# A change to a kernel

A Trainium2 kernel in raw Bass. Each change is traced through the code before it is run; then its result is given, and at the end why.

## The inputs

From the reference program:

~~~python
D_MODEL = 1024
BATCH = 1
SEQ = 512
DEPTH = 2
DEC_BATCH = 8
DEC_SEQ = 4
PAST_LEN = 512
PAGE_SIZE = 128
N_A_LAYERS = DEPTH // 2
N_B_LAYERS = DEPTH - N_A_LAYERS
CHUNK = 128
E_A = 2 * D_MODEL
N_GROUPS_A = 8
GROUP_A = E_A // N_GROUPS_A
N_HEADS = 16
HEAD_DIM = 64
E_B = N_HEADS * HEAD_DIM
Q_BLOCK = 128
PLE_DIM = 256
SB_BIAS_INIT = -7.0
EPS = 1e-6
kernel_name = "yoco_gmlp_stickbreaking_step"
_drawn_inputs = setup_inputs
def setup_inputs(seed: int = 0) -> dict:
    key = jax.random.key(seed)
    ks = jax.random.split(key, 24)
    f32 = jnp.float32
    n_pages = PAST_LEN // PAGE_SIZE
    n_used = DEC_BATCH * n_pages
    n_pool = n_used + n_used // 4
    nrm = lambda k, shape, s: (jax.random.normal(k, shape, f32) * s).astype(f32)
    page_table = jax.random.permutation(ks[4], n_pool)[:n_used].reshape(DEC_BATCH, n_pages).astype(jnp.int32)
    return {
        "x_prompt": nrm(ks[0], (BATCH, SEQ, D_MODEL), 1.0),
        "x_sample": nrm(ks[1], (DEC_BATCH, DEC_SEQ, D_MODEL), 1.0),
        "cache_k": nrm(ks[2], (n_pool, PAGE_SIZE, N_HEADS, HEAD_DIM), 1.0),
        "cache_v": nrm(ks[3], (n_pool, PAGE_SIZE, N_HEADS, HEAD_DIM), 1.0),
        "page_table": page_table,
        "p_prompt": nrm(ks[5], (DEPTH, BATCH, SEQ, PLE_DIM), 1.0),
        "p_sample": nrm(ks[6], (DEPTH, DEC_BATCH, DEC_SEQ, PLE_DIM), 1.0),
        "g_norm": 1.0 + nrm(ks[7], (DEPTH, D_MODEL), 0.02),
        "w_in_a": nrm(ks[8], (N_A_LAYERS, D_MODEL, 3 * E_A), D_MODEL ** -0.5),
        "ln_v_g": 1.0 + nrm(ks[9], (N_A_LAYERS, E_A), 0.02),
        "ln_v_b": nrm(ks[10], (N_A_LAYERS, E_A), 0.02),
        "w_spatial": nrm(ks[11], (N_A_LAYERS, N_GROUPS_A, CHUNK, CHUNK), CHUNK ** -0.5),
        "b_spatial": nrm(ks[12], (N_A_LAYERS, N_GROUPS_A, CHUNK), 0.02),
        "w_out_a": nrm(ks[13], (N_A_LAYERS, E_A, D_MODEL), 0.5 * E_A ** -0.5),
        "g_kv": 1.0 + nrm(ks[14], (D_MODEL,), 0.02),
        "w_kv": nrm(ks[15], (D_MODEL, 2 * E_B), D_MODEL ** -0.5),
        "w_in_b": nrm(ks[16], (N_B_LAYERS, D_MODEL, 2 * E_B), D_MODEL ** -0.5),
        "w_out_b": nrm(ks[17], (N_B_LAYERS, E_B, D_MODEL), E_B ** -0.5),
        "b_sb": SB_BIAS_INIT + nrm(ks[22], (N_B_LAYERS, N_HEADS), 0.1),
        "w_ple": nrm(ks[18], (DEPTH, PLE_DIM, D_MODEL), 0.5 * PLE_DIM ** -0.5),
        "g_ple": 1.0 + nrm(ks[19], (DEPTH, D_MODEL), 0.02),
        "w_ple_gate": nrm(ks[20], (DEPTH, D_MODEL, D_MODEL), D_MODEL ** -0.5),
        "g_final": 1.0 + nrm(ks[21], (D_MODEL,), 0.02),
    }
def setup_inputs(seed=0):
    import zlib
    import numpy as np
    out = dict(_drawn_inputs(seed))
    spreads = {}
    factors = {'cache_k': 24.12,
     'g_norm': 2.781,
     'ln_v_g': 7.79,
     'ln_v_b': 7.985,
     'b_spatial': 8.0,
     'g_kv': 8.229,
     'b_sb': 64.0,
     'g_ple': 64.0,
     'g_final': 7.525,
     'cache_v': 8.0,
     'w_in_b': 8.0,
     'w_out_b': 8.0}
    for name, (base, spread) in spreads.items():
        noise = np.random.default_rng([zlib.crc32(name.encode()), seed]).standard_normal(out[name].shape)
        drawn = base * np.exp(spread * noise) if base else spread * noise
        out[name] = __import__('jax').numpy.asarray(drawn.astype(out[name].dtype))
    for name, factor in factors.items():
        out[name] = (out[name] * factor).astype(out[name].dtype)
    return out
~~~

## The kernel

This version passes the check below. Parts that the changes do not touch are left out, as marked.

~~~python
from contextlib import ExitStack, contextmanager
import concourse.bass as bass
from concourse import mybir
F32 = mybir.dt.float32
F32R = mybir.dt.float32r
BF16 = mybir.dt.bfloat16
I32 = mybir.dt.int32
ACT = mybir.ActivationFunctionType
ALU = mybir.AluOpType
P = 128
SLOTS = 4
AHEAD = 3
EPS = 1e-6
FAR = -1e30
class Count:
    def __init__(self, start=0):
        self.before, self.here, self.reg, self.per = start, 0, None, 0
    def now(self, ahead=0):
        n = self.before + self.here + ahead
        return n if self.reg is None else self.reg * self.per + n
    def step(self, n=1):
        self.here += n
    def slot(self, ring, ahead=0):
        assert self.per % ring == 0
        return (self.before + self.here + ahead) % ring
    def lap(self, ring, ahead=0):
        assert self.per % ring == 0
        n = (self.before + self.here + ahead) // ring
        return n if self.reg is None else self.reg * (self.per // ring) + n
@contextmanager
def repeat(eng, turns, *counts):
    with eng.Fori(0, turns) as i:
        for c, per in counts:
            c.before, c.here, c.reg, c.per = c.before + c.here, 0, i, per
        yield i
        for c, per in counts:
            assert c.here == per, (c.here, per)
    for c, per in counts:
        c.before, c.here, c.reg, c.per = c.before + per * turns, 0, None, 0
def build(nc, x_prompt, x_sample, cache_k, cache_v, page_table, p_prompt, p_sample, g_norm, w_in_a, ln_v_g,
          ln_v_b, w_spatial, b_spatial, w_out_a, g_kv, w_kv, w_in_b, w_out_b, b_sb, w_ple, g_ple, w_ple_gate,
          g_final, y_prompt, y_sample, k_prompt, v_prompt, k_sample, v_sample, chunk_v_sample):
    D = g_kv.shape[0]
    TP = x_prompt.shape[1]
    NB, NQ = x_sample.shape[0], x_sample.shape[1]
    NS = NB * NQ
    T = TP + NS
    TH = T // 2
    KT = D // P
    E_A = ln_v_g.shape[1]
    NG = w_spatial.shape[1]
    NH = b_sb.shape[1]
    DH = D // NH
    NP = NH // 2
# ... lines 55 to 57 left out
    PKT = PLE // P
    NPOOL = cache_k.shape[0]
    PAGES = page_table.shape[1]
    HALF = E_A // D
    SCALE = float(DH) ** -0.5
    HQ = NH * NQ
# ... lines 64 to 78 left out
    ck_v = cache_k.rearrange("g t h d -> g t (h d)")
    cv_v = cache_v.rearrange("g t h d -> g t (h d)")
    N_AV = E_A // P
# ... lines 82 to 86 left out
    END_B = END_PL0 + 4 * NP
    END_BO = END_B + KT
    END = END_BO + N_PL
    with ExitStack() as ctx:
        def sem(name):
            return ctx.enter_context(nc.semaphore(name))
        top = [nc.sbuf_base + (-nc.sbuf_base) % 32]
# ... lines 94 to 98 left out
        def place(name, shape, dt=F32, at=None):
            where = top[0] if at is None else at[0]
            t = nc.alloc_sbuf_tensor_at(name, shape, dt, offset=where)
            if at is None:
                top[0] += size(shape)
            else:
                at[0] += size(shape)
            return t
# ... lines 107 to 121 left out
        bias_row = place("bias_row", [HQ, 1])
        pages = place("pages", [1, NB * PAGES], I32)
# ... lines 124 to 133 left out
        g_ple_c = [col(KT), col(KT)]
        g_final_c = col(KT)
        ln_g_c = col(E_A // P)
        ln_b_c = col(E_A // P)
# ... lines 138 to 145 stand in the diff
        top[0] += 4 * size([P, KT, T])
        x1_base = at_x1[0]
        x0_base = at_x0[0]
        act_hi = [place("act_hi0", [P, KT, T], F32R, at_x0), None]
# ... lines 150 to 152 left out
        at = [x1_base]
# ... lines 154 to 158 left out
        assert at[0] <= at_x1[0]
        area = top[0]
        at = [area]
# ... lines 162 to 174 left out
        at = [area]
# ... lines 176 to 178 left out
        at = [area]
# ... lines 180 to 189 left out
        at = [area]
# ... lines 191 to 200 left out
        relz = place("relz", [P, 2, TP], F32, at)
        wts = place("wts", [P, 2, TP], F32, at)
        o_s = place("o_s", [P, TP], F32, at)
# ... lines 204 to 210 stand in the diff
        kts = place("kts", [P, NP, NS], F32, at_s)
        qts = place("qts", [P, NP, NS], F32, at_s)
        qts_hi = place("qts_hi", [P, NP, NS], F32R, at_s)
        qts_lo = place("qts_lo", [P, NP, NS], F32R, at_s)
        silu_s = place("silu_s", [P, NP, NS], F32, at_s)
        ks_nat = place("ks_nat", [NS, D], F32, at_s)
        vs_nat = place("vs_nat", [NS, D], F32, at_s)
        ends.append(at_s[0])
        sp_n = place("sp_n", [NS, NH, NS], F32, ats)
        qz_hi = place("qz_hi", [P, NP * QZ], F32R, ats)
        qz_lo = place("qz_lo", [P, NP * QZ], F32R, ats)
        new = [ats[0]]
        qbd = place("qbd", [P, NP, 2, NS], F32, ats)
        xs_n = place("xs_n", [NS, NH, NS], F32, ats)
        as_n = place("as_n", [NS, NH, NS], F32, ats)
        ws_n = place("ws_n", [NS, NH, NS], F32, ats)
        z_row = place("z_row", [HQ, PAGES * P], F32, new)
        sp_b = place("sp_b", [P, PAGES, HQ], F32, new)
        ws_b = place("ws_b", [P, PAGES, HQ], F32, new)
        o_row = place("o_row", [HQ, D], F32, new)
        assert new[0] <= ats[0] and PAGES * P == NH * NS
# ... lines 232 to 242 stand in the diff
        y_nat = place("y_nat", [P, TT, D], F32, at)
        ends.append(at[0])
        assert max(ends) <= nc.sbuf_usable_end, (max(ends), nc.sbuf_usable_end)
        sq_b = sq_a
        acc = [ctx.enter_context(nc.psum_tensor(f"acc{n}", [P, 2, 512], F32)) for n in range(2)]
        zb = [ctx.enter_context(nc.psum_tensor(f"zb{n}", [P, 512], F32)) for n in range(2)]
        ob = [ctx.enter_context(nc.psum_tensor(f"ob{n}", [P, 512], F32)) for n in range(2)]
        def wait_apart(eng, semaphore, value):
            if isinstance(value, int):
                if value > 0:
                    eng.wait_ge(semaphore, value)
                return
            value = eng.to_reg(value)
            eng.wait_ge(const_set, N_CONST)
            eng.wait_ge(semaphore, value)
# ... lines 258 to 271 left out
        lo_made = sem("lo_made")
        panel_done = sem("panel_done")
        turned = sem("turned")
# ... lines 275 to 298 left out
        kv_out = [sem(f"kv_out{b}") for b in range(2)]
# ... lines 300 to 308 left out
        act_step = sem("act_step")
# ... lines 310 to 314 left out
        o_full = sem("o_full")
        o_read = sem("o_read")
        sg_ready = sem("sg_ready")
# ... lines 318 to 324 stand in the diff
        kp_hi_made = sem("kp_hi_made")
        zrow_full = sem("zrow_full")
        zrow_read = sem("zrow_read")
        v_full = sem("v_full")
# ... lines 329 to 339 left out
        exps_done = sem("exps_done")
# ... lines 341 to 344 left out
        N_START = 1 + KT + 2
# ... lines 346 to 350 left out
        TURN_S = N_START + N_AV + 4 + PKT + KT + 2 * NP
        TURNS_B = KT // 2
# ... lines 353 to 363 left out
        def _(sp):
            panel = Count()
            def load(src):
                if panel.reg is None and panel.now() < SLOTS:
                    pass
                else:
                    sp.wait_ge(lo_made, panel.now(1 - SLOTS))
                s = panel.slot(SLOTS)
                sp.dma_start(raw[:, s, :, :], src).then_inc(raw_in[s], 16)
# ... lines 373 to 377 left out
            for src, n in ((g_norm[0], KT), (g_norm[1], KT), (g_kv, KT), (g_ple[0], KT), (g_ple[1], KT),
                           (g_final, KT), (ln_v_g[0], E_A // P), (ln_v_b[0], E_A // P)):
                sp.dma_start(params[r:r + n, :], src.rearrange("(r c) -> r c", c=P)).then_inc(params_in, 16)
# ... lines 381 to 390 left out
            sp.dma_start(pages[:, :], page_table.rearrange("(a b) g -> a (b g)", a=1)).then_inc(pages_in, 16)
# ... lines 392 to 421 left out
            def load_pair(i):
# ... lines 423 to 425 left out
                for k in range(2):
                    load(w_in_b_v[:, :, bass.ds(i * P + k * D, P)] if not isinstance(i, int) else
                         w_in_b_v[:, :, i * P + k * D:i * P + k * D + P])
            def store_pair(i, b):
                sp.wait_ge(acc_read, i * 6 + (ACC_B + 5 + 2))
                cs = bass.ds(i * P, P) if not isinstance(i, int) else slice(i * P, (i + 1) * P)
                sp.dma_start(kp_v[:, :, cs], k_nat[:, b, :, :]).then_inc(kv_out[b], 16)
                sp.dma_start(vp_v[:, :, cs], vb_nat[:, b, :, :]).then_inc(kv_out[b], 16)
            load_pair(0)
            load_pair(1)
            with repeat(sp, NP // 2 - 1, (panel, 8)) as m:
# ... lines 437 to 439 left out
            for n in range(AHEAD):
                load(w_out_b_v[:, :, n * P:(n + 1) * P])
            store_pair(NP - 2, 0)
            store_pair(NP - 1, 1)
# ... lines 444 to 477 stand in the diff
            for t in range(TT):
                sp.wait_ge(acc_read, ACC_Y + t + 1 + 2)
                if t < QB:
# ... lines 481 to 484 left out
            assert panel.now() == END
        @block.gpsimd
        def _(pool):
            panel, accs, sq_n, news, blk = Count(), Count(), Count(), Count(), Count()
# ... lines 489 to 506 left out
            pool.affine_select(out=rep[:, :, :], in_=rep[:, :, :], compare_op=ALU.not_equal, fill=1.0, base=0,
                               pattern=[[0, NB], [-1, NQ]], channel_multiplier=1).then_inc(const_set, 1)
            pool.affine_select(out=blockdiag[:, :, :], in_=blockdiag[:, :, :], compare_op=ALU.is_ge, fill=0.0,
                               base=0, pattern=[[-NQ, NB], [0, NQ]], channel_multiplier=1).then_inc(const_set, 1)
# ... lines 511 to 537 left out
            def scale(gain):
                s = panel.slot(SLOTS)
                pool.wait_ge(raw_in[s], panel.lap(SLOTS) * 16 + 16)
# ... lines 541 to 644 left out
            pool.wait_ge(o_lo, NP)
            pool.memset(qbd[:, :, :, :], 0.0).then_inc(qbd_set, 1)
            pool.wait_ge(qbd_set, 1)
            for e in range(2):
                r = slice(e * DH, (e + 1) * DH)
# ... lines 650 to 656 left out
            def queries(b):
                bq = slice(b * NQ, (b + 1) * NQ) if isinstance(b, int) else bass.ds(b * NQ, NQ)
                for n, (dst, src) in enumerate(((qz_hi, qts_hi), (qz_lo, qts_lo))):
                    wait_apart(pool, qz_set, b * 4 + 2 * n)
                    for e in range(2):
# ... lines 662 to 671 stand in the diff
                scale_next()
            embed()
        @block.scalar
        def _(act):
            panel, accs, news, roots = Count(), Count(), Count(), Count()
            def split_next():
                if panel.reg is None and panel.now() >= END:
# ... lines 679 to 682 left out
                nc.scalar.activation(w_hi[:, s, :, :], raw[:, s, :, :], ACT.Copy).then_inc(hi_made, 1)
                panel.step()
            def split_x(n, into, embedded=False):
# ... lines 686 to 691 left out
                nc.scalar.activation(act_hi[into][:, sl(n), :], h[:, sl(n), :], ACT.Copy).then_inc(x_hi, 1)
# ... lines 693 to 707 left out
            def split_p(layer):
                for kt in range(PKT):
                    accs.step()
                    act.wait_ge(acc_read, accs.now(2))
                    nc.scalar.activation(p_hi[:, kt, :], p_t[:, kt, :], ACT.Copy).then_inc(p_hi_made, 1)
                act.wait_ge(wp_in, 16 * (layer + 1))
                nc.scalar.activation(wp_hi[:, :, :], wp_raw[:, :, :], ACT.Copy).then_inc(wp_hi_made, 1)
# ... lines 715 to 735 left out
            def mix_tile(j, jy, k, last=False):
# ... lines 737 to 745 left out
                nc.scalar.activation(act_hi[1][:, bass.ds(jy, 1), :].rearrange("p a t -> p (a t)"), s_t[:, :],
                                     ACT.Copy).then_inc(x_hi, 1)
# ... lines 748 to 790 left out
            blk, wblk, opair, ah = Count(), Count(), Count(), Count()
            def logs(n, a):
# ... lines 793 to 797 left out
                nc.scalar.activation(z, zb[n % 2][:, 0:w], ACT.Abs, bias=bias_of(a, e)).then_inc(act_step, 1)
                ah.step()
                act.wait_ge(act_step, ah.now())
                nc.scalar.activation(z, z, ACT.Exp, scale=-1.0).then_inc(act_step, 1)
                ah.step()
                act.wait_ge(act_step, ah.now())
# ... lines 804 to 843 left out
            nc.scalar.activation(qts_hi[:, :, :], qts[:, :, :], ACT.Copy).then_inc(q_split, 1)
            pair_step(NP, 0, False, True, True)
            samp = Count()
            def logs_s(dst):
                ah.step()
                act.wait_ge(act_step, ah.now())
                nc.scalar.activation(dst, dst, ACT.Exp, scale=-1.0).then_inc(act_step, 1)
                ah.step()
                act.wait_ge(act_step, ah.now())
                nc.scalar.activation(dst, dst, ACT.Ln, bias=1.0).then_inc(logs_done, 1)
            tiles = Count(TURN_S)
            def split_keys(twos):
                for two in twos:
                    tiles.step()
                    wait_apart(act, turned, tiles.now())
                    nc.scalar.activation(kp_hi[:, 2 * two:2 * two + 2, :], acc[tiles_acc.slot(2)][:, :, :], ACT.Copy)\
                        .then_inc(kp_hi_made, 1)
                    tiles_acc.step()
            def logs_b():
                wait_apart(act, zs_full, samp.now(1))
                nc.scalar.activation(sp_b[:, :, :].rearrange("p g n -> p (g n)"), zb[0][:, 0:PAGES * HQ], ACT.Abs)\
                    .then_inc(act_step, 1)
                logs_s(sp_b[:, :, :].rearrange("p g n -> p (g n)"))
            def step_s(logs=True, keys=True):
# ... lines 868 to 880 stand in the diff
            split_keys(range(KT // 2))
            act.wait_ge(xs_done, 1)
            nc.scalar.activation(as_n[:, :, :], xs_n[:, :, :], ACT.Abs).then_inc(act_step, 1)
            logs_s(as_n[:, :, :])
# ... lines 885 to 893 stand in the diff
            act.wait_ge(os_sum, 1)
            nc.scalar.activation(act_hi[0][:, :, TP:T], os_s[:, :, :], ACT.Copy).then_inc(o_hi, 1)
            accs.step(ACC_BO - PKT - ACC_S)
            split_p(1)
            with repeat(act, KT // SLOTS, (panel, SLOTS), (accs, SLOTS)) as i:
# ... lines 899 to 906 left out
        def _(pe):
            panel, accs, blk = Count(), Count(), Count()
# ... lines 909 to 913 left out
            def products(t, s, xh, xl, kts, start, stop, split=None, sum_at=None):
                for kt in kts:
# ... lines 916 to 919 left out
                    for wt, xt in ((w_hi, xh), (w_hi, xl), (w_lo, xh)):
                        for c in range(2):
                            mm = pe.matmul(t[:, c, 0:TH], wt[:, s, kt, :], xt[:, kt, c * TH:(c + 1) * TH],
# ... lines 923 to 925 left out
            def gemm_by_halves(a, ready, value):
                pe.wait_ge(lo_made, panel.now(1))
                t = take_acc()
                s = panel.slot(SLOTS)
                for c in range(2):
                    if c == 1:
                        pe.wait_ge(ready, value)
                    for kt in range(KT):
                        for wt, xt in ((w_hi, act_hi[a]), (w_hi, act_lo[a]), (w_lo, act_hi[a])):
                            mm = pe.matmul(t[:, c, 0:TH], wt[:, s, kt, :], xt[:, kt, c * TH:(c + 1) * TH],
                                           start=kt == 0 and wt is w_hi and xt is act_hi[a],
                                           stop=kt == KT - 1 and wt is w_lo)
                mm.then_inc(panel_done, 1)
                panel.step()
            def gemm(a, split=None, sum_at=None):
                pe.wait_ge(lo_made, panel.now(1))
# ... lines 942 to 945 left out
            def turn_tokens(src):
# ... lines 947 to 949 left out
                pe.transpose(t[0:NS, 1, 0:P], src[:, TP:T], ident[:, :]).then_inc(turned, 1)
            def sum_squares():
                sums.step()
                pe.wait_ge(squared, sums.now() * KT)
                for c in range(2):
                    mm = pe.matmul(zb[c][:, 0:TH], ones[:, :], sumsq[:, c * TH:(c + 1) * TH], start=True, stop=True)
                mm.then_inc(ssq_out, 1)
# ... lines 957 to 960 left out
            pe.transpose(t[:, 0, 0:N_COL], params[:, :], ident[0:N_COL, 0:N_COL]).then_inc(turned, 1)
            pe.wait_ge(x_in, 16 * TT)
            for n in range(KT):
# ... lines 964 to 966 left out
                pe.transpose(t[:, 1, 0:NS], x_nat[0:NS, QB, n * P:(n + 1) * P], ident[0:NS, 0:NS])\
                    .then_inc(turned, 1)
            pe.wait_ge(small_in, 80)
            for half in range(2):
                t = take_acc()
                for g in range(NG // 2):
                    mm = pe.transpose(t[:, 0, g * P:(g + 1) * P], ws_nat[:, half * (NG // 2) + g, :], ident[:, :])
                mm.then_inc(turned, 1)
# ... lines 975 to 989 left out
            pe.matmul(t[0:NS, 0, 0:NG * NQ], rep[:, :, :], ws_t[:, :, 0:NQ], start=True, stop=True)\
                .then_inc(turned, 1)
            for half in range(2):
                t = take_acc()
                pe.matmul(t[:, 0, :], ones[:, :], ws_t[:, half * 4:half * 4 + 4, :], start=True, stop=True)\
                    .then_inc(turned, 1)
            pe.wait_ge(acc_read, accs.now())
            t = take_acc()
            pe.matmul(t[:, 0, 0:NG * NS], ones[0:NS, :], ws_ts[:, :, :, :], start=True, stop=True)\
                .then_inc(turned, 1)
# ... lines 1000 to 1029 left out
            def embed(layer, a):
                for n in range(KT):
# ... lines 1032 to 1037 left out
                    cs = slice(n * P, (n + 1) * P)
                    for kt in range(PKT):
                        for wt, xt in ((wp_hi, p_hi), (wp_hi, p_lo), (wp_lo, p_hi)):
                            for c in range(2):
                                mm = pe.matmul(t[:, c, 0:TH], wt[:, kt, cs], xt[:, kt, c * TH:(c + 1) * TH],
# ... lines 1043 to 1047 left out
            def logits(n, par):
# ... lines 1049 to 1058 left out
            def after(n):
# ... lines 1060 to 1063 left out
                for soft in (soft_hi, soft_lo):
# ... lines 1065 to 1069 left out
                    mm = pe.matmul(zb[n % 2][:, 0:w], negtri_r[:, :], soft[:, e, soft_at(kb):soft_at(kb) + w],
                                   start=False, stop=soft is soft_lo, skip_group_check=True)
                mm.then_inc(after_done, 1)
            def values(n, par):
# ... lines 1074 to 1080 left out
                mm = pe.matmul(ob[par][r, kb * P:TP], vb_nat[:, par, kb, r], wts[:, n % 2, 0:w],
                               start=kb == QB - 1, stop=kb == 0, skip_group_check=True)
                if n == 2 * QB - 1:
                    mm.then_inc(o_full, 1)
            def pair_step(par, dense, att, prev, first=False):
                for n in range(2 * QB):
# ... lines 1087 to 1090 left out
                    if dense:
                        s = panel.slot(SLOTS)
                        if n % 2 == 0:
                            pe.wait_ge(lo_made, panel.now(1))
                            t = take_acc()
                        half = range(KT // 2) if n % 2 == 0 else range(KT // 2, KT)
                        mm = products(t, s, act_hi[1], act_lo[1], half, n % 2 == 0, n % 2 == 1,
                                      KT * 4 if first and n < 2 else None, KT - 1 if first and n == 1 else None)
                        if n % 2 == 1:
                            mm.then_inc(panel_done, 1)
# ... lines 1101 to 1121 left out
            kseq, lseq, seq = Count(), Count(), Count()
            def keys(twos):
                if twos[0] == 0:
                    pe.wait_ge(k_in, kseq.now() * (16 * PAGES) + 16 * PAGES)
                    kseq.step()
                for two in twos:
                    t = take_acc()
                    for m in range(2):
                        for g in range(PAGES):
                            mm = pe.transpose(t[:, m, g * P:(g + 1) * P],
                                              kpage[:, g, (2 * two + m) * P:(2 * two + m + 1) * P], ident[:, :])
                    mm.then_inc(turned, 1)
            def logits_s():
                pe.wait_ge(acc_read, accs.now(2))
                pe.wait_ge(qz_set, lseq.now(1) * 4)
                lseq.step()
                for hp in range(NP):
                    cs = slice(hp * HQ, (hp + 1) * HQ)
                    for wt, xt in ((qz_hi, kp_hi), (qz_hi, kp_lo), (qz_lo, kp_hi)):
                        mm = pe.matmul(ob[0][0:HQ, :], wt[:, cs], xt[:, hp, :],
                                       start=hp == 0 and wt is qz_hi and xt is kp_hi, stop=hp == NP - 1 and wt is qz_lo)
                mm.then_inc(zrow_full, 1)
            def turn_logits():
                pe.wait_ge(zrow_read, lseq.now())
                for g in range(PAGES):
                    mm = pe.matmul(zb[0][:, g * HQ:(g + 1) * HQ], z_row[:, g * P:(g + 1) * P], ident[0:HQ, 0:HQ],
                                   start=g == 0, stop=False, skip_group_check=True)
                mm.then_inc(zs_full, 1)
            def after_s():
                pe.wait_ge(softs_done, seq.now(2))
                z = zb[0][:, 0:PAGES * HQ]
                zv = z.rearrange("p (g n) -> p g n", g=PAGES)
                bs = bass.ds(seq.now(), 1) if seq.reg is not None else slice(seq.now(), seq.now() + 1)
                sn = sp_n[:, :, :].rearrange("p h (b q) -> p b h q", q=NQ)[:, bs, :, :]
                for g in range(PAGES):
                    pe.matmul(zv[:, g, :], negones[0:NS, :], sn, start=False, stop=False, skip_group_check=True)
                for n in range(1, PAGES):
                    pe.matmul(z[:, 0:(PAGES - n) * HQ], negones[:, :],
                              sp_b[:, n:, :].rearrange("p g n -> p (g n)"), start=False, stop=False,
# ... lines 1161 to 1174 stand in the diff
                for hp in range(NP):
                    mm = pe.matmul(ob[0][:, hp * 2 * NQ:(hp + 1) * 2 * NQ], o_row[:, hp * P:(hp + 1) * P],
# ... lines 1177 to 1197 stand in the diff
                mm = pe.matmul(zb[0][0:NS, hp * 2 * NS:(hp + 1) * 2 * NS], kts[:, hp, :],
                               qbd[:, hp, :, :], start=hp == 0, stop=False, skip_group_check=True)
            pe.matmul(zb[0][0:NS, :], ident_b[0:NS, 0:NS], unseen_n[:, :, :, :], start=False, stop=False,
                      skip_group_check=True).then_inc(zs_full, 1)
            pe.wait_ge(o_lo, NP)
            logits_s()
            pe.wait_ge(softs_done, 1)
            pe.matmul(zb[0][0:NS, :], negtri[0:NS, 0:NS], sp_n[:, :, :], start=False, stop=True,
                      skip_group_check=True).then_inc(afters_done, 1)
            pe.wait_ge(exps_done, 1)
            for hp in range(NP):
                mm = pe.matmul(ob[1][:, hp * 2 * NS:(hp + 1) * 2 * NS], vs_nat[:, hp * P:(hp + 1) * P],
                               ws_n[:, 2 * hp:2 * hp + 2, :], start=hp == 0, stop=hp == NP - 1,
                               skip_group_check=True)
# ... lines 1212 to 1222 stand in the diff
                    gemm_by_halves(0, o_lo, NP + 1)
                else:
                    gemm(0)
            embed(1, 1)
            pe.wait_ge(y_scaled, KT)
            for tt in range(TT):
                n = P if tt < QB else NS
                if tt == 2:
                    pe.wait_ge(squared, (sums.now() + 1) * KT)
                    for c in range(TT):
                        m = P if c < QB else NS
                        mm = pe.matmul(zb[0][0:m, c:c + 1], sumsq[:, c * P:c * P + m], ones[:, 0:1], start=c == 0,
                                       stop=c == TT - 1, skip_group_check=True)
                    mm.then_inc(ssq_out, 1)
                t = take_acc()
                for kt in range(KT):
                    mm = pe.transpose(t[0:n, kt // 4, (kt % 4) * P:(kt % 4 + 1) * P],
                                      y_t[:, kt, tt * P:tt * P + n], ident[:, :])
                mm.then_inc(turned, 1)
            assert panel.now() == END
        @block.vector
        def _(dve):
            panel, done, accs, turns, own, xt = Count(), Count(), Count(), Count(), Count(), Count()
            def split_next():
# ... lines 1247 to 1250 left out
                dve.tensor_tensor(w_lo[:, s, :, :], raw[:, s, :, :], w_hi[:, s, :, :].bitcast(F32), ALU.subtract)\
                    .then_inc(lo_made, 1)
# ... lines 1253 to 1259 left out
            def turn():
                turns.step()
                dve.wait_ge(turned, turns.now())
# ... lines 1263 to 1265 left out
            def lo_x(n, into, src=None):
                xt.step()
                dve.wait_ge(x_hi, xt.now())
                one = lambda x: x[:, sl(n), :].rearrange("p a t -> p (a t)")
                dve.tensor_tensor(one(act_lo[into]), one(h) if src is None else src[:, :],
                                  one(act_hi[into]).bitcast(F32), ALU.subtract).then_inc(x_lo, 1)
# ... lines 1272 to 1312 left out
            with repeat(dve, N_AV // SLOTS, (panel, SLOTS), (done, SLOTS), (accs, 2 * SLOTS), (turns, SLOTS)) as i:
                for k in range(SLOTS + 1):
# ... lines 1315 to 1319 left out
                    if k > 0:
                        t = turn()
                        cs = bass.ds(i * (SLOTS * P) + (k - 1) * P, P)
# ... lines 1323 to 1449 left out
            def out_pair(a, par):
# ... lines 1451 to 1453 left out
                dve.tensor_tensor(o_s[:, :], ob[par][:, :], silu_g[:, par, :], ALU.mult).then_inc(o_read, 1)
                dve.wait_ge(o_read, opair.now(2))
                dve.wait_ge(o_hi, opair.now())
                one = lambda x: x[:, sl(a), 0:TP].rearrange("p a t -> p (a t)")
                dve.tensor_tensor(one(act_lo[0]), o_s[:, :], one(act_hi[0]).bitcast(F32), ALU.subtract)\
                    .then_inc(o_lo, 1)
            def turned_pair(dst, dst_s, i, par):
                t = turn()
                cs = slice(i * P, (i + 1) * P) if isinstance(i, int) else bass.ds(i * P, P)
# ... lines 1463 to 1465 left out
            def pair_step(i, par, dense, att, prev, stored):
                for n in range(2 * QB):
# ... lines 1468 to 1471 left out
                    if dense and n == 4:
                        if stored is not None:
                            dve.wait_ge(kv_out[par], stored)
# ... lines 1475 to 1497 left out
                    if dense and n == 7:
                        t = product()
                        if att:
                            dve.wait_ge(sg_ready, i if isinstance(i, int) else i)
# ... lines 1502 to 1515 left out
            samp, kseq = Count(), Count()
            def split_keys(twos):
                for two in twos:
                    kseq.step()
                    dve.wait_ge(kp_hi_made, kseq.now())
# ... lines 1521 to 1524 left out
            def logits_out():
                zrow.step()
                dve.wait_ge(zrow_full, zrow.now())
                dve.tensor_scalar(z_row[:, :], ob[0][0:HQ, :], bias_row[:, 0:1], None, ALU.add).then_inc(zrow_read, 1)
            def soft_b():
                samp.step()
                dve.wait_ge(logs_done, samp.now())
                dve.scalar_tensor_tensor(sp_b[:, :, :].rearrange("p g n -> p (g n)"), zb[0][:, 0:PAGES * HQ], 0.0,
                                         sp_b[:, :, :].rearrange("p g n -> p (g n)"), ALU.max, ALU.add)\
                    .then_inc(softs_done, 1)
            def output_row(c):
                halves_v.step()
                dve.wait_ge(v_full, halves_v.now())
                dve.tensor_copy(o_row[:, c * 512:(c + 1) * 512], [zb[1], ob[1]][c][0:HQ, :]).then_inc(v_read, 1)
            def outputs(b):
                outs.step()
                dve.wait_ge(os_full, outs.now())
                bq = bass.ds(b * NQ, NQ) if not isinstance(b, int) else slice(b * NQ, (b + 1) * NQ)
                for e in range(2):
                    r = slice(e * DH, (e + 1) * DH)
                    ov = ob[0][r, 0:HQ].rearrange("p (a e q) -> p a e q", e=2, q=NQ)[:, :, e, :]
# ... lines 1546 to 1551 stand in the diff
                if more:
                    split_keys(range(0, 2))
                output_row(1)
                if logits:
                    soft_b()
# ... lines 1557 to 1563 stand in the diff
            dve.wait_ge(kv_out[0], 16 * NP)
            dve.wait_ge(kv_out[1], 16 * NP)
            split_keys(range(KT // 2))
            dve.wait_ge(zs_full, 1)
# ... lines 1568 to 1576 left out
            outs.step()
            dve.wait_ge(os_full, 1)
            for e in range(2):
                r = slice(e * DH, (e + 1) * DH)
                ins = dve.tensor_copy(on_s[r, :, :], ob[1][r, :].rearrange("p (a e n) -> p a e n", e=2, n=NS)[:, :, e, :])
            ins.then_inc(os_read, 1)
            dve.wait_ge(os_read, 1)
# ... lines 1584 to 1590 stand in the diff
            dve.wait_ge(os_read, NB + 1)
            dve.tensor_tensor(os_s[:, :, :], os_s[:, :, :], silu_s[:, :, :], ALU.mult).then_inc(os_sum, 1)
            dve.wait_ge(os_sum, 1)
            dve.wait_ge(o_hi, NP + 1)
            dve.tensor_tensor(act_lo[0][:, :, TP:T], os_s[:, :, :], act_hi[0][:, :, TP:T].bitcast(F32),
                              ALU.subtract).then_inc(o_lo, 1)
            split_p(1)
            with repeat(dve, KT // SLOTS, (panel, SLOTS), (done, SLOTS), (accs, SLOTS), (xt, SLOTS)) as i:
# ... lines 1599 to 1620 left out
def kernel(**inputs):
# ... lines 1622 to 1634 left out
    outs = [xp, xs, tuple(xp[:2]) + heads, tuple(xp[:2]) + heads, tuple(xs[:2]) + heads, tuple(xs[:2]) + heads,
# ... lines 1636 to 1641 left out
~~~

## The check

Each version is built for the chip and then run in the instruction-level simulator with its race detector on. The run must end, and the outputs must be finite and agree with the reference within bounds. A version can fail by a data race, a semaphore race, a deadlock, NaN or inf, wrong values, a read of memory that it has not written, or a refusal by the build. The simulator fills memory that was never written with NaN and refuses most reads of bytes that still belong to an earlier tile. The race detector takes semaphore waits and drains, with what follows from them, as order. Queue order serves between TensorE's matmuls and transposes, except in the row-tile case below; on another engine it does not order a compute instruction's write after an earlier compute instruction's read, whatever the distance. It also counts as data races, when nothing orders them, two engines on one PSUM bank and 32-partition quadrant, reads included; two matmuls from different row tiles of one tiling mode into one bank and quadrant; and two Pool instructions in which different Q7 cores both read or both write the same 16 partitions, the cores being counted from each operand's start partition. A wait on an engine's compute instruction covers its earlier compute instructions. Most reads of SBUF or PSUM bytes last written under another tensor's name are refused, padding included.

## Change 1, to the kernel above

~~~diff
--- before.py
+++ after.py
@@ -138,8 +138,15 @@
         h = place("h", [P, KT, T])
         ms = place("ms", [P, T])
         rinv = place("rinv", [P, T])
+        at = [top[0]]
         sumsq = place("sumsq", [P, T])
+        ws_hi = place("ws_hi", [P, PAGES, NH * NQ], F32R, at)
+        ws_lo = place("ws_lo", [P, PAGES, NH * NQ], F32R, at)
+        assert at[0] <= top[0]
+        at = [top[0]]
         raw = place("raw", [P, SLOTS, KT, P])
+        vp_lo = place("vp_lo", [P, PAGES, D], F32R, at)
+        assert at[0] <= top[0]
         w_hi = place("w_hi", [P, SLOTS, KT, P], F32R)
         w_lo = place("w_lo", [P, SLOTS, KT, P], F32R)
         at_x0, at_x1 = [top[0]], [top[0] + 2 * size([P, KT, T])]
@@ -204,7 +211,7 @@
         ats = [area]
         kp_hi = place("kp_hi", [P, KT, PAGES * P], F32R, ats)
         kp_lo = place("kp_lo", [P, KT, PAGES * P], F32R, ats)
-        vpage1 = place("vpage1", [P, PAGES, D], F32, ats)
+        vp_hi = place("vp_hi", [P, PAGES, D], F32R, ats)
         at_s = [max(at[0], ats[0] + size([NS, NH, NS]) + 2 * size([P, NP * QZ]) + size([P, NP, 2, NS]) +
                     3 * size([NS, NH, NS]))]
         at_s0 = at_s[0]
@@ -232,11 +239,10 @@
         assert ats[0] <= at_s0
         at = [x1_base]
         kpage = place("kpage", [P, PAGES, D], F32, at)
-        vpage0 = place("vpage0", [P, PAGES, D], F32, at)
+        vpage = place("vpage", [P, PAGES, D], F32, at)
         os_s = place("os_s", [P, NP, NS], F32, at)
         on_s = place("on_s", [P, NP, NS], F32, at)
         assert at[0] <= at_x1[0]
-        vpage = [vpage0, vpage1]
         at = [x0_base]
         y_t = place("y_t", [P, KT, T], F32, at)
         at = [max(ends[1], area)]
@@ -318,7 +324,10 @@
         o_hi = sem("o_hi")
         o_lo = sem("o_lo")
         k_in = sem("k_in")
-        v_in = [sem(f"v_in{n}") for n in range(2)]
+        v_in = sem("v_in")
+        v_hi_made = sem("v_hi_made")
+        v_lo_made = sem("v_lo_made")
+        ws_split = sem("ws_split")
         bias_in = sem("bias_in")
         q_split = sem("q_split")
         qz_set = sem("qz_set")
@@ -444,34 +453,35 @@
             sp.dma_start(k_sample.rearrange("b q h d -> (b q) (h d)"), ks_nat[:, :]).then_inc(out_done, 16)
             sp.dma_start(v_sample.rearrange("b q h d -> (b q) (h d)"), vs_nat[:, :]).then_inc(out_done, 16)
             sp.wait_ge(pages_in, 16)
-            def load_pages(k=None, v=None):
-                for b, dst, src, landed in ((k, kpage, ck_v, k_in), (v, v is not None and vpage[v[1]], cv_v,
-                                                                     v is not None and v_in[v[1]])):
-                    if b is None:
-                        continue
-                    b = b[0]
+            def page_of(b, g):
+                one = pages[0:1, bass.ds(b * PAGES + g, 1)] if not isinstance(b, int) else \
+                    pages[0:1, b * PAGES + g:b * PAGES + g + 1]
+                return sp.value_load(one, min_val=0, max_val=NPOOL - 1)
+            def load_keys(b):
+                for g in range(PAGES):
+                    src = ck_v[bass.ds(page_of(b, g), 1), :, :].rearrange("a t d -> t (a d)")
+                    sp.dma_start(kpage[:, g, :], src).then_inc(k_in, 16)
+            def load_values(b, before=True):
+                for c in range(2):
+                    if before:
+                        wait_apart(sp, v_lo_made, b * 2 + (c - 1))
+                    cs = slice(c * D // 2, (c + 1) * D // 2)
                     for g in range(PAGES):
-                        one = pages[0:1, bass.ds(b * PAGES + g, 1)] if not isinstance(b, int) else \
-                            pages[0:1, b * PAGES + g:b * PAGES + g + 1]
-                        page = sp.value_load(one, min_val=0, max_val=NPOOL - 1)
-                        sp.dma_start(dst[:, g, :], src[bass.ds(page, 1), :, :].rearrange("a t d -> t (a d)"))\
-                            .then_inc(landed, 16)
+                        src = cv_v[bass.ds(page_of(b, g), 1), :, cs].rearrange("a t d -> t (a d)")
+                        sp.dma_start(vpage[:, g, cs], src).then_inc(v_in, 16)
             sp.wait_ge(panel_done, END_B + SLOTS)
-            load_pages((0,), (0, 0))
-            sp.wait_ge(turned, TURN_S + KT // 2)
-            load_pages((1,))
-            sp.wait_ge(o_lo, NP)
-            sp.wait_ge(kv_out[0], 16 * NP)
-            sp.wait_ge(kv_out[1], 16 * NP)
-            load_pages(None, (1, 1))
-            with sp.Fori(0, NB // 2 - 1) as m:
-                for b in range(2):
-                    wait_apart(sp, turned, m * (2 * TURNS_B) + (TURN_S + TURNS_B * (b + 2)))
-                    load_pages((m * 2 + (2 + b),))
-                    wait_apart(sp, v_full, m * 4 + (2 * b + 2))
-                    load_pages(None, (m * 2 + (2 + b), b))
+            load_keys(0)
+            load_values(0, False)
+            sp.wait_ge(turned, TURN_S + TURNS_B)
+            load_keys(1)
+            with sp.Fori(0, NB - 2) as m:
+                wait_apart(sp, turned, m * TURNS_B + (TURN_S + 2 * TURNS_B))
+                load_keys(m + 2)
+                load_values(m + 1)
+            load_values(NB - 1)
             sp.wait_ge(zrow_full, NB)
             embed_inputs(1)
+            sp.wait_ge(v_full, 2 * NB)
             for n in range(AHEAD, KT):
                 load(w_out_b_v[:, :, n * P:(n + 1) * P])
             embed_panels(1)
@@ -662,10 +672,22 @@
                         r = slice(e * DH, (e + 1) * DH)
                         pool.tensor_copy(dst[r, :].rearrange("p (a n) -> p a n", n=QZ)[:, :, e * NQ:(e + 1) * NQ],
                                          src[r, :, bq]).then_inc(qz_set, 1)
+            def split_values(b):
+                for c in range(2):
+                    if c == 0:
+                        wait_apart(pool, qz_set, b * 4 + (4 if isinstance(b, int) and b == NB - 1 else 8))
+                    wait_apart(pool, v_hi_made, b * 2 + (c + 1))
+                    cs = slice(c * D // 2, (c + 1) * D // 2)
+                    pool.tensor_tensor(vp_lo[:, :, cs], vpage[:, :, cs], vp_hi[:, :, cs].bitcast(F32), ALU.subtract)\
+                        .then_inc(v_lo_made, 1)
             queries(0)
+            pool.wait_ge(lo_made, END_B + AHEAD)
             with pool.Fori(0, NB - 1) as m:
                 wait_apart(pool, zrow_full, m + 1)
+                wait_apart(pool, v_lo_made, m * 2)
                 queries(m + 1)
+                split_values(m)
+            split_values(NB - 1)
             accs.step(ACC_BO - ACC_PL0)
             for n in range(KT):
                 squares(n)
@@ -868,13 +890,27 @@
                 samp.step()
                 wait_apart(act, afters_done, samp.now())
                 nc.scalar.activation(ws_b[:, :, :].rearrange("p g n -> p (g n)"), zb[0][:, 0:PAGES * HQ], ACT.Exp)\
-                    .then_inc(exps_done, 1)
+                    .then_inc(act_step, 1)
+                ah.step()
+                act.wait_ge(act_step, ah.now())
+                nc.scalar.activation(ws_hi[:, :, :], ws_b[:, :, :], ACT.Copy).then_inc(exps_done, 1)
                 if keys:
                     split_keys(range(0, 2))
                 if logs:
+                    split_values(0)
                     logs_b()
                 if keys:
                     split_keys(range(2, KT // 2))
+                if logs:
+                    split_values(1)
+            vhalf = Count()
+            def split_values(c, used=True):
+                if used:
+                    wait_apart(act, v_full, vhalf.now(-1))
+                vhalf.step()
+                act.wait_ge(v_in, vhalf.now() * (16 * PAGES))
+                cs = slice(c * D // 2, (c + 1) * D // 2)
+                nc.scalar.activation(vp_hi[:, :, cs], vpage[:, :, cs], ACT.Copy).then_inc(v_hi_made, 1)
             tiles_acc = Count(ACC_S)
             act.wait_ge(kv_out[0], 16 * NP)
             act.wait_ge(kv_out[1], 16 * NP)
@@ -885,9 +921,12 @@
             samp.step()
             act.wait_ge(ds_done, 1)
             nc.scalar.activation(ws_n[:, :, :], xs_n[:, :, :], ACT.Exp).then_inc(exps_done, 1)
+            act.wait_ge(o_lo, NP)
+            split_values(0, False)
             logs_b()
             split_keys(range(KT // 2))
-            with repeat(act, NB - 2, (samp, 1), (ah, 2), (tiles, TURNS_B), (tiles_acc, TURNS_B)):
+            split_values(1, False)
+            with repeat(act, NB - 2, (samp, 1), (ah, 3), (tiles, TURNS_B), (tiles_acc, TURNS_B), (vhalf, 2)):
                 step_s()
             step_s(True, False)
             step_s(False, False)
@@ -1161,14 +1200,17 @@
                               skip_group_check=True)
                 pe.matmul(z, negtri[:, :], sp_b[:, :, :].rearrange("p g n -> p (g n)"), start=False, stop=True,
                           skip_group_check=True).then_inc(afters_done, 1)
-            def values_s(par, c):
+            def values_s(c):
                 if c == 0:
-                    pe.wait_ge(exps_done, seq.now(2))
-                    pe.wait_ge(v_in[par], seq.lap(2) * (16 * PAGES) + 16 * PAGES)
+                    pe.wait_ge(ws_split, seq.now(1))
                     seq.step()
+                pe.wait_ge(v_lo_made, seq.now() * 2 + (c - 1))
+                cs = slice(c * D // 2, (c + 1) * D // 2)
                 for g in range(PAGES):
-                    mm = pe.matmul(vb_bank[c][0:HQ, :], ws_b[:, g, :], vpage[par][:, g, c * 512:(c + 1) * 512],
-                                   start=g == 0, stop=g == PAGES - 1)
+                    for wt, xt in ((ws_hi, vp_hi), (ws_hi, vp_lo), (ws_lo, vp_hi)):
+                        mm = pe.matmul(v_bank[c][0:HQ, :], wt[:, g, :], xt[:, g, cs],
+                                       start=g == 0 and wt is ws_hi and xt is vp_hi,
+                                       stop=g == PAGES - 1 and wt is ws_lo)
                 mm.then_inc(v_full, 1)
             def turn_outputs():
                 pe.wait_ge(v_read, seq.now() * 2)
@@ -1177,21 +1219,21 @@
                                    ident[0:HQ, hp * 2 * NQ:(hp + 1) * 2 * NQ], start=hp == 0, stop=hp == NP - 1,
                                    skip_group_check=True)
                 mm.then_inc(os_full, 1)
-            def step_s(par, logits=True, more=True):
+            def step_s(logits=True, more=True):
                 after_s()
                 if logits:
                     pe.wait_ge(os_read, seq.now(1))
                     logits_s()
-                values_s(par, 0)
+                values_s(0)
                 if more:
                     keys(range(0, 2))
-                values_s(par, 1)
+                values_s(1)
                 if logits:
                     turn_logits()
                 if more:
                     keys(range(2, KT // 2))
                 turn_outputs()
-            vb_bank = [zb[1], ob[1]]
+            v_bank = [zb[1], ob[1]]
             keys(range(KT // 2))
             pe.wait_ge(qbd_set, 3)
             for hp in range(NP):
@@ -1212,11 +1254,10 @@
             mm.then_inc(os_full, 1)
             turn_logits()
             keys(range(KT // 2))
-            with repeat(pe, NB // 2 - 1, (accs, 2 * TURNS_B), (kseq, 2), (lseq, 2), (seq, 2)):
-                step_s(0)
-                step_s(1)
-            step_s(0, True, False)
-            step_s(1, False, False)
+            with repeat(pe, NB - 2, (accs, TURNS_B), (kseq, 1), (lseq, 1), (seq, 1)):
+                step_s()
+            step_s(True, False)
+            step_s(False, False)
             turn_p(1)
             for n in range(KT):
                 if n == 0:
@@ -1546,6 +1587,10 @@
                     ins = dve.tensor_tensor(os_s[r, :, bq], ov, on_s[r, :, bq], ALU.add)
                 ins.then_inc(os_read, 1)
             def step_s(b, logits=True, more=True):
+                wlo.step()
+                dve.wait_ge(exps_done, wlo.now(1))
+                dve.tensor_tensor(ws_lo[:, :, :], ws_b[:, :, :], ws_hi[:, :, :].bitcast(F32), ALU.subtract)\
+                    .then_inc(ws_split, 1)
                 if logits:
                     logits_out()
                 output_row(0)
@@ -1557,7 +1602,7 @@
                 if more:
                     split_keys(range(2, KT // 2))
                 outputs(b)
-            zrow, outs, halves_v = Count(), Count(), Count()
+            zrow, outs, halves_v, wlo = Count(), Count(), Count(), Count()
             z = zb[0][0:NS, :].rearrange("p (h t) -> p h t", t=NS)
             bc = bias[0:NS, :][:, :, None].to_broadcast([NS, NH, NS])
             samp.step()
@@ -1584,7 +1629,7 @@
             soft_b()
             split_keys(range(KT // 2))
             with repeat(dve, NB - 2, (turns, TURNS_B), (accs, TURNS_B), (samp, 1), (kseq, TURNS_B), (zrow, 1),
-                        (outs, 1), (halves_v, 2)) as m:
+                        (outs, 1), (halves_v, 2), (wlo, 1)) as m:
                 step_s(m)
             step_s(NB - 2, True, False)
             step_s(NB - 1, False, False)
~~~

### Trace

1. The diff, in order.
- Placement: `ws_hi`/`ws_lo` share `sumsq`'s bytes and `vp_lo` shares `raw`'s; `vp_hi` replaces `vpage1`, and one `vpage` replaces the pair.
- Semaphores: `v_in` becomes a single semaphore. `v_hi_made`, `v_lo_made`, `ws_split` are new.
- SP: `load_keys`, and `load_values` by halves of 512 columns. The loop is now `NB - 2` single steps, and there is a new wait on `v_full`, `2 * NB`.
- ACT: `ws_hi` copy, `split_values` into `vp_hi`, `ah` at 3 per trip, `vhalf` at 2.
- PE: three-product `values_s` into zb[1] and ob[1], waiting on `ws_split` and `v_lo_made`. The counts of `kseq`, `lseq` and `seq` are 1 per trip.
- DVE: `ws_lo` subtract at the head of `step_s`, counter `wlo`.

2. Space. `sumsq` is 544 * 4 = 2176 B. `ws_hi` plus `ws_lo` is 2 * 4 * 64 * 4 = 2048 B, so the assert holds. `raw` is 4 * 8 * 128 * 4 = 16384 B and `vp_lo` is 4 * 1024 * 4 = 16384 B, an exact fit. `vp_hi` has `vpage1`'s size, and `vpage` has `vpage0`'s.

3. Weights chain. Does `exps_done` still count right? The `ws_n` exp makes it 1, and batch 0's `ws_hi` copy makes it 2. DVE does `wlo.step()` then waits `wlo.now(1)` = 2; for batch 7 it waits 9, which is 1 + 8. PE waits `ws_split` >= `seq.now(1)`, which is 1 for batch 0 and 8 for batch 7. The new Exp increments `act_step`, then `ah.step()` and the wait follow. With the two in `logs_s` that makes 3, as the repeat states.

4. Reuse of `ws_hi`, `ws_lo`, `ws_b`. ACT rewrites `ws_b` and `ws_hi` for batch b+1 after `afters_done`. PE issues that matmul after `values_s` of batch b, and after `softs_done` from a DVE instruction that follows batch b's `ws_lo` subtract. The readers on PE and DVE are covered. DVE rewrites `ws_lo` after `exps_done`, which carries the same order. The later `sumsq` writes by Pool sit in `squares`, first in the `squares(n)` loop before `embed()`. Their own wait is left out, and nothing printed contradicts an order there.

5. `vp_lo` over `raw`. Pool waits `lo_made` >= `END_B + AHEAD`, so the three early w_out_b panels must have been split. Where ACT and DVE issue those splits is left out. In the other direction SP waits `v_full` >= 16 before the remaining w_out_b loads, and the matmul after PE's last read of `vp_lo` increments `v_full` to 16. This direction closes.

6. Pool's counts. Trip m=0 waits `zrow_full` 1, runs `queries(1)` (`qz_set` reaches 8), and `split_values(0)` waits 0 * 4 + 8 = 8. Trip m=6 waits 32 with eight sets of queries issued. The last call has b=7 and waits 28 + 4 = 32. `v_hi_made` is waited at 1, 2 for batch 0 and 15, 16 for batch 7. The copies of `queries` start at partitions 0 and 64 while the subtract starts at 0. The `qz_set` wait before the subtract and the `v_lo_made` wait (m * 2) before the next queries keep different Q7 cores apart.

7. Does a cycle form? PE step 0 issues `logits_s` for batch 1, which needs `qz_set` 8, and Pool gives that before `split_values(0)`. PE `values_s(0)` needs `v_lo_made` 1, from `v_hi_made` 1, from ACT's first `split_values(0, False)`. ACT in step 0 waits `v_full` 1 and then `v_in` 192. SP trip 0 waits `turned` `TURN_S + 8`, met by the keys of batch 1 before PE's loop. It then loads keys 2 and values 1, needing `v_lo_made` 1 and 2. A middle trip shifts by one, and the final `load_values(7)` waits 13 and 14, both produced for batch 6. No cycle appears.

8. Overwriting `vpage` and `vp_hi`. SP's wait on `v_lo_made` covers Pool's read, and through `v_hi_made` ACT's read. ACT overwrites half c of `vp_hi` after `v_full` >= `vhalf.now(-1)`: with `vhalf` 2 that is 1 (half 0), with 3 it is 2 (half 1). PE's read is behind it, and so is Pool's through `v_lo_made`.

9. Does the count on `v_in` identify the landed half? The old code had one semaphore per buffer. Its next load into a buffer came only after `v_full`, so only four copies were outstanding on each. Now `load_values(0, False)` issues `sp.dma_start(vpage[:, g, cs], src).then_inc(v_in, 16)` four times for half 0. With `before=False` it goes straight on to four more for half 1. All eight can be in flight on one semaphore.

10. ACT's first consumer is `act.wait_ge(v_in, vhalf.now() * (16 * PAGES))` with `vhalf` = 1, a wait for 64. The eight copies add up to 128. Any mix of partial completions can reach 64, for instance three copies of half 0 and one of half 1. The Trainium skill's "DMA: Bandwidth & Descriptors" says completion is not FIFO per issuing engine. It also says copies in flight that share a semaphore can fill each other's count, so one is needed per in-flight slot.

11. Could another wait order half 0 before ACT's read? ACT waits `ds_done` and `o_lo` first. Neither comes from a page load, and SP waits for no `v_in` at all. `turned` on SP concerns `kpage` only. Nothing closes it.

12. Do later trips have the same fault? Batch 1's half 1 is issued at `v_lo_made` >= 2, which says nothing of batch 1's half 0, so the wait for 192 is ambiguous too. By contrast `k_in` stays sound: the next keys load only after `turned` for the current ones, which followed their full 64.

13. Remaining legality. Products pair F32R with F32R, 512 fp32 columns fill one bank, and one start and one stop flag bracket the twelve matmuls. Pool touches only SBUF.

14. Weighing. The counts, reuse and space all hold where printed. The fault met first is the wait for 64 on `v_in`, which half 1's increments can meet. It is structural on every schedule. The unordered read of `vpage` is its consequence, so the forecast is a semaphore race on `v_in`, with a data race on `vpage` as the nearest alternative report.

Verdict before the run: it fails with a semaphore race (chance of passing: 9 in 100).

### Result

The version failed with a semaphore race.

~~~text
SemaphoreRace: Activation (I-2858) waits for semaphore $161 v_in >= 64, which can be met by SP (I-573) (incremented it to 16), SP (I-587) (incremented it to 32), SP (I-601) (incremented it to 48), SP (I-615) (incremented it to 64) and also by SP (I-631) (incremented it to 80), SP (I-647) (incremented it to 96), SP (I-663) (incremented it to 112), SP (I-679) (incremented it to 128): on hardware the wait may pass after either.
~~~

## Trying a fix

Steps 9, 10 and 12 found it: I-2858 waits for `v_in` >= 64, which SP's I-573 to I-615 (half 0) or I-631 to I-679 (half 1) can meet. Each half of `vpage` needs its own semaphore, counted once per batch.

~~~diff
--- before.py
+++ after.py
@@ -325,5 +325,5 @@
         o_lo = sem("o_lo")
         k_in = sem("k_in")
-        v_in = sem("v_in")
+        v_in = [sem(f"v_in{c}") for c in range(2)]
         v_hi_made = sem("v_hi_made")
         v_lo_made = sem("v_lo_made")
@@ -469,5 +469,5 @@
                     for g in range(PAGES):
                         src = cv_v[bass.ds(page_of(b, g), 1), :, cs].rearrange("a t d -> t (a d)")
-                        sp.dma_start(vpage[:, g, cs], src).then_inc(v_in, 16)
+                        sp.dma_start(vpage[:, g, cs], src).then_inc(v_in[c], 16)
             sp.wait_ge(panel_done, END_B + SLOTS)
             load_keys(0)
@@ -909,5 +909,5 @@
                     wait_apart(act, v_full, vhalf.now(-1))
                 vhalf.step()
-                act.wait_ge(v_in, vhalf.now() * (16 * PAGES))
+                act.wait_ge(v_in[c], vhalf.now(1 - c) * (8 * PAGES))
                 cs = slice(c * D // 2, (c + 1) * D // 2)
                 nc.scalar.activation(vp_hi[:, :, cs], vpage[:, :, cs], ACT.Copy).then_inc(v_hi_made, 1)
~~~

`vhalf.now(1 - c)` is 2b + 2 for either half, so the waits are 64(b + 1), up to 512. The next batch's copies into half c follow `v_lo_made` for that half, hence ACT's wait on `v_in[c]`, so no uncounted increment can fill it. The remaining risk is a fault that the first stop hid, likely around `vp_lo` over `raw` or the left-out splits behind `lo_made`. A pass is more likely. Chance of passing: 77 in 100.

The patched version passed the check.

The pass confirms that with one semaphore per half, each awaited at 64 per batch, the race on `v_in` is gone; the patched version was not run on a chip. This cures the fault and adds no wait: both halves of batch 0 may still be in flight together. It gives up nothing of the change, at the price of one more semaphore. The three edits were tested only together. No fault appeared in the places that the forecast feared.

## Why change 1 failed

A count identifies a landed half only if every increment that the wait does not count is ordered after the wait, or after the increments that it counts. One semaphore per in-flight slot, which the Trainium skill's "DMA: Bandwidth & Descriptors" asks for, is one way to get this when the copies are not ordered. Before the change, `v_in[par]` and the `v_full` wait ahead of each reload kept it.

A chip would be harmed: ACT could copy a `vpage` half before all its bytes land. That page reports stale reads on trn2 from such sharing.

The trace in hindsight. The forecast was right. Steps 9 and 10 decided it, and step 11 ruled out another ordering. Step 12's later ambiguity, in the wait for 192, follows from the code, but the message stops at the first wait; the patched version removes it with the same lines.

Steps 4 and 5 rested partly on left-out lines: the wait inside `squares`, and where the three early panels are split. The patched version keeps those lines and the overlaid placements, so its pass settles them for the checker. The cycle check in step 7 and the counts in steps 3 and 6 also stand there unchanged, apart from the `v_in` waits.

To carry over. When a load is split into parts that are consumed separately, check for each wait whether a copy that it does not count can add to the same semaphore before the copies that it counts have landed and before the wait has passed. If one can, the count does not say which part landed.
